# A change to a kernel

A Trainium2 kernel in Tile. Each change is traced through the code before it is run; then its result is given, and at the end why.

## The inputs

From the reference program:

~~~python
D_MODEL = 1024
BATCH = 1
SEQ = 256
DEPTH = 2
HEAD_DIM = 64
ROPE_THETA = 10000.0
NORM_EPS = 1e-6
D_FF = 4 * D_MODEL
Q_BLOCK = 128
A_HEADS = D_MODEL // (2 * HEAD_DIM)
IDX_HEADS = 4
DSA_TOPK = 256
B_HEADS = D_MODEL // (2 * HEAD_DIM)
B_KV_GROUPS = 2
CMP_BLOCK = 32
CMP_STRIDE = 16
CMP_HIDDEN = 256
SLC_BLOCK = 64
SLC_TOPN = 16
WINDOW = 512
C_HEADS = D_MODEL // (2 * HEAD_DIM)
EVEN_SPLITS = (A_HEADS * HEAD_DIM, HEAD_DIM, HEAD_DIM, IDX_HEADS * HEAD_DIM, HEAD_DIM, IDX_HEADS, B_HEADS * HEAD_DIM, 6 * B_KV_GROUPS * HEAD_DIM, 3 * B_HEADS)
EVEN_IN = sum(EVEN_SPLITS)
EVEN_MIX = (A_HEADS + B_HEADS) * HEAD_DIM
ODD_MIX = C_HEADS * 2 * HEAD_DIM
ODD_IN = 3 * ODD_MIX
N_MIXERS = 2
N_POOL_LAYERS = (DEPTH + 1) // 2
N_MOBA_LAYERS = DEPTH // 2
POOL_WINDOWS = (2, 4, 8, 16)
N_POOL_GROUPS = len(POOL_WINDOWS)
POOL_GROUP = D_MODEL // N_POOL_GROUPS
N_HEADS = D_MODEL // HEAD_DIM
MOBA_BLOCK = 256
MOBA_TOPK = 3
Q_CHUNK = 128
NUM_BUCKETS = 32
EPS = 1e-6
def setup_inputs(seed=0):
    out = dict(first_inputs(seed))
    for name, value in second_inputs(seed + 1).items():
        if name != "x":
            out[name + "_2"] = value
    return out
def setup_inputs(seed=0):
    import zlib
    import numpy as np
    out = dict(_drawn_inputs(seed))
    spreads = {}
    factors = {'even_cmp_pe': 8.0,
     'odd_lambda': 8.0,
     'norm_mix_2': 8.0,
     'norm_mlp_2': 4.654,
     'pool_scale_2': 4.25,
     'norm_final_2': 7.892,
     'rel_bias_2': 4.937}
    for name, (base, spread) in spreads.items():
        noise = np.random.default_rng([zlib.crc32(name.encode()), seed]).standard_normal(out[name].shape)
        drawn = base * np.exp(spread * noise) if base else spread * noise
        out[name] = jnp.asarray(drawn.astype(out[name].dtype))
    for name, factor in factors.items():
        out[name] = (out[name] * factor).astype(out[name].dtype)
    return out
~~~

## The kernel

This version passes the check below. Parts that the changes do not touch are left out, as marked.

~~~python
import math
from collections import deque
from contextlib import ExitStack
import concourse.bass as bass
import concourse.tile as tile
from concourse import mybir
from concourse._compat import with_exitstack
F32 = mybir.dt.float32
F32R = mybir.dt.float32r
BF16 = mybir.dt.bfloat16
I32 = mybir.dt.int32
AF = mybir.ActivationFunctionType
ALU = mybir.AluOpType
AX = mybir.AxisListType
D = 1024
T = 256
NK = 8
EPS = 1e-6
NEG = -1e30
LAMBDA_INIT = 0.8 - 0.6 * math.exp(-0.3)
C0_W = 476
K_ID, K_C, K_S, K_CM, K_M2, K_BM, K_SUM = 0, 128, 256, 384, 414, 798, 806
K_END = 838
V_MIX0, V_MIX1, V_MLP0, V_MLP1, V_FIN, V_MIX0B, V_MIX1B, V_MLP0B, V_MLP1B, V_PS, V_FINB = range(11)
PIECE, PIECE_ATT, RAW_RING, WP_RING = 1024, 512, 4, 3
AHEAD = 2
SUMS_AT, ROWS_AT, HID_AT, HOOK_AT = 9, 3, 10, 8
# ... lines 28 to 30 left out
TURN = ((1.46, 6.0), (0.0, 6.25), (0.0, 3.2))
OFF_RING = (("w1", 0, 0), ("w1", 0, 1), ("w1", 1, 0))
VEC_EVAC = ((), (0,), (0,))
ORDER0 = (("c", 0), ("c", 1), ("c", 3), ("c", 2), ("w1", 0), ("w1", 1), ("c", 4))
FILL0 = (0.0, 0.33, 5.4, 0.0)
CMP_WAIT = 1.02
QA_P = "am"
QB_P = "tm"
QI_P = "aa"
CMP_P = "tmpmam"
SCC_P = "am"
CPS_P = "ap"
ADD_QI = "GV"
ADD_QB = "GV"
ADD_QA = "GV"
ADD_D = "GG"
NSA_V = (6, 7, 9, 10, 11)
DSA_G = (2, 3, 4, 6, 7)
F_TOPK = 4.04
F_L0 = (3, (17, 0.3, 0.05), (22, 0.0, 0.74), (99, 0.0, 1.3))
F_DIFF = (2, (5, 1.4, 2.5), (15, 0.3, 0.6), (99, 0.6, 0.6))
TURN1 = (8.5, 1.64)
SUBLN_LAG = 2
F_MOBA = (2, (8, 0.48, 2.56), (16, 0.6, 0.6), (99, 0.6, 0.6))
class Background:
    def __init__(self):
        self.q = []
    def add(self, gen, front=False):
        e = [gen, 0.0]
        self.q.insert(0 if front else len(self.q), e)
        return e
    def elapse(self, us):
        for e in self.q:
            e[1] -= us
    def step(self):
# ... lines 66 to 80 left out
        return v
    def fill(self, us):
        while us > 0 and any(e[1] <= 0 for e in self.q):
            us -= self.step()
    def finish(self, e=None):
        while self.q if e is None else any(o is e for o in self.q):
            self.step()
@with_exitstack
def two_blocks_kernel(ctx: ExitStack, tc: tile.TileContext, A, out):
    nc = tc.nc
    ctx.enter_context(tc.manual_schedule())
    pool = lambda name, bufs, **k: ctx.enter_context(tc.tile_pool(name=name, bufs=bufs, **k))
    const = pool("const", 1)
    big = pool("big", 1)
    rawp = pool("rawp", RAW_RING)
# ... lines 96 to 99 left out
    PS = bass.MemoryType.PSUM
    acc_p = pool("acc_p", 4, space=PS)
    mm_p = pool("mm_p", 2, space=PS)
# ... lines 103 to 105 left out
    PP = dict(t=tp_p, p=pv_p, m=mm_p, a=acc_p)
    V, S, G, PE = nc.vector, nc.scalar, nc.gpsimd, nc.tensor
    bg = Background()
    fill = bg.fill
    def act(o, i, func=AF.Copy, **k):
        S.activation(o, i, func, **k)
    def tt(o, a, b, op, eng=None):
        (eng or V).tensor_tensor(o, a, b, op=op)
    def stt(o, a, s, b, op0, op1, **k):
        V.scalar_tensor_tensor(o, a, s, b, op0=op0, op1=op1, **k)
    def ts(o, a, s0, s1, op0, op1=None):
        if op1 is None:
            V.tensor_scalar(o, a, s0, None, op0=op0)
        else:
            V.tensor_scalar(o, a, s0, s1, op0=op0, op1=op1)
    def w2k(dt=F32, n=512, name="w2k"):
        return work.tile([128, n], dt, tag="w2k", name=name)
    def sm(n, tag, bufs=4):
        return small.tile([128, n], F32, tag=tag, bufs=bufs, name=tag)
    def att(n, name, dt=F32):
        return big.tile([128, n], dt, tag=name, name=name)
    def mm(ps, a, b, start, stop):
        PE.matmul(ps, a, b, start=start, stop=stop, skip_group_check=True)
    def mm3(ps, a, b, first, last):
        mm(ps, a[0], b[0], first, False)
        mm(ps, a[0], b[1], False, False)
        mm(ps, a[1], b[0], False, last)
    x = big.tile([128, NK, T], F32, name="x")
    xh = big.tile([128, NK, T + 2], F32R, name="xh")
    xl = big.tile([128, NK, T + 2], F32R, name="xl")
    vecs = const.tile([128, 11, 8], F32, name="vecs")
    kc = const.tile([128, K_END], F32, name="kc")
# ... lines 138 to 141 left out
    ones = const.tile([128, 128], F32, name="ones")
    pet = const.tile([128, 2, 16], F32, name="pet")
    w2t = const.tile([128, 2, 2, 64], F32, name="w2t")
    subg = const.tile([128, 1], F32, name="subg")
    bmod = const.tile([128, 96], F32, name="bmod")
    ccol = const.tile([128, 8], F32, name="ccol")
    cact = const.tile([128, D], F32, name="cact")
    mod = const.tile([128, 96], F32, name="mod")
    items = []
    def want(key, ap, n=2048):
        items.append((key, ap, n))
# ... lines 153 to 160 left out
    def want_mlp(name, up, down, o):
        for s in range(16 + AHEAD):
            if s < 16:
                want((name, "u", s), up[o + s])
            if s >= AHEAD:
                want((name, "d", s - AHEAD), down[o + s - AHEAD])
# ... lines 167 to 185 left out
    class Weights:
        def __init__(self):
            self.raw, self.hl = {}, {}
            self.cur = -1
            self.i = self.o = 0
            self.lows = deque()
            self.size = PIECE
            self.next = 0
            self.plain = [k[0] == "w1" for k, _, _ in items]
            self.off = {}
        def load(self):
            while self.next < len(items) and items[self.next][0] in OFF_RING:
                self.next += 1
            if self.next < len(items):
                i, (_, ap, n) = self.next, items[self.next]
                self.raw[i] = rawp.tile([128, 2048], F32, tag="raw", name="raw")
                nc.sync.dma_start(self.raw[i][:, :n], ap)
            self.next += 1
        def load_off(self, key, parts):
            i = next(i for i, it in enumerate(items) if it[0] == key)
            o = 0
            for t in parts:
                nc.sync.dma_start(t, items[i][1][:, o:o + t.shape[1]])
                o += t.shape[1]
            self.off[key] = parts
        def high(self):
# ... lines 212 to 217 left out
            if o == 0:
                self.hl[i] = (wp.tile([128, 2048], F32R, tag="whi", name="whi"),
                              wp.tile([128, 2048], F32R, tag="wlo", name="wlo"))
# ... lines 221 to 223 left out
        def low(self):
            i, o, e = self.lows.popleft()
            hi, lo = self.hl[i]
            tt(lo[:, o:e], self.raw[i][:, o:e], hi[:, o:e].bitcast(F32), ALU.subtract)
            if e == items[i][2]:
                del self.raw[i]
                self.load()
        def piece(self):
            self.high()
            if len(self.lows) > 1:
                self.low()
        def progress(self, frac):
            t = self.cur
            for _ in range(WP_RING - 1):
                t += 1
                while t < len(items) and self.plain[t]:
                    t += 1
            while self.i < len(items) and (self.i < t or (self.i == t and self.o < frac * items[t][2])):
                self.piece()
            if frac == 1.0:
                while self.lows:
                    self.low()
        def get(self, *key):
            self.cur += 1
            assert items[self.cur][0] == key, (items[self.cur][0], key)
            while self.i <= self.cur:
                self.high()
            while self.lows and self.lows[0][0] <= self.cur:
                self.low()
            self.hl.pop(self.cur - 1, None)
            if self.raw.pop(self.cur - 1, None) is not None:
                self.load()
            n = items[self.cur][2]
            if self.plain[self.cur]:
                ts_ = self.off.get(key) or [self.raw[self.cur]]
                m = ts_[0].shape[1] // 256
                return lambda k: ts_[k // m][:, k % m * 256:(k % m + 1) * 256]
            return [t[:, :n] for t in self.hl[self.cur]]
    W = Weights()
    class Modulation:
        def __init__(self):
            self.t, self.n = {}, 0
        def load(self, i):
            if i < 96:
                self.t[i] = gp.tile([128, D], F32, tag="graw", name="graw")
                nc.sync.dma_start(self.t[i], A["w_mod"][i])
        def start(self):
            t = sm(8, "silu", 1)
            act(t, ccol, AF.Exp, scale=-1.0)
            yield -1.0
            ts(t, t, 1.0, None, ALU.add)
            V.reciprocal(t, t)
            tt(t, t, ccol, ALU.mult)
            yield -1.5
            for h in range(2):
                act(cact[:, h * 512:(h + 1) * 512], as_rows(t[:, 4 * h:4 * h + 4], 4))
                yield 0.9
        def step(self):
            i = self.n
            if i < 96:
                self.n += 1
                raw = self.t.pop(i)
                stt(raw, raw, 1.0, cact, ALU.mult, ALU.mult, accum_out=mod[:, i:i + 1])
                self.load(i + 2)
    M = Modulation()
    def scaled_split(k, g):
        scaled_high(k, g)
        scaled_low(k, g)
    def scaled_high(k, g):
        act(xh[:, k, :T], x[:, k, :], AF.Copy, scale=g)
    def scaled_low(k, g):
        stt(xl[:, k, :T], x[:, k, :], g, xh[:, k, :T].bitcast(F32), ALU.mult, ALU.subtract)
    def rsqrt(ss, n, scale):
        v = sm(8, "rs_v")[:, :n]
        ts(v, ss, scale, EPS, ALU.mult, ALU.add)
        return rsqrt_of(v, n)
    def rsqrt_of(v, n):
        t = sm(8, "rs_t")[:, :n]
        y = sm(8, "rs_y")[:, :n]
        ts(t.bitcast(I32), v.bitcast(I32), 1, None, ALU.logical_shift_right)
        ts(y.bitcast(I32), t.bitcast(I32), -1.0, float(0x5f3759df), ALU.mult, ALU.add)
        ts(v, v, -0.5, None, ALU.mult)
        for _ in range(3):
            tt(t, y, y, ALU.mult)
            tt(t, t, v, ALU.mult)
            stt(y, t, 1.5, y, ALU.add, ALU.mult)
        return y
    def ps_tile(p, name):
        return p.tile([128, 512], F32, tag={acc_p: "acc", mm_p: "mm", tp_p: "tp", pv_p: "pv"}[p], name=name)
    def as_rows(r, n, p=tp_p):
        ps = ps_tile(p, "rw")
        for i in range(n):
            PE.transpose(ps[:, i * 128:(i + 1) * 128], r[:, i:i + 1].to_broadcast([128, 128]), ident)
        return ps[:, :n * 128]
    def pair(j):
        return x[:, 2 * j:2 * j + 2, :].rearrange("p a t -> p (a t)")
    class Stats:
        def __init__(self, w=None, p=tp_p, join=True):
            self.ps, self.w, self.sq, self.p, self.join = None, w, {}, p, join
            self.m = 1 if w is None else w.shape[2]
        def square(self, j):
            self.sq[j] = w2k(name="sq")
            act(self.sq[j], pair(j), AF.Square)
            if j and self.join and self.w is None:
                self.add(j, G)
                if j == 3:
                    tt(self.sq[0][:, :T], self.sq[0][:, :T], self.sq[0][:, T:], ALU.add, G)
        def add(self, j, eng):
            tt(self.sq[0], self.sq[0], self.sq.pop(j), ALU.add, eng)
        def sum(self, j):
# ... lines 334 to 341 left out
            for i in range(1 if joined else 2):
                wk = ones[:, 0:1] if self.w is None else self.w[:, 2 * j + i, :]
                for b in range(2):
                    mm(self.ps[:, b * m:(b + 1) * m], sq[:, i * T + b * 128:i * T + (b + 1) * 128], wk,
                       first and i == 0 and b == 0, not self.sq and (joined or i == 1))
        def sums(self):
            for j in range(4):
                self.sum(j)
        def cols(self):
            return self.ps[:, :2 * self.m]
        def rstd(self, name):
            y = small.tile([128, 2], F32, tag=name, bufs=1, name=name)
            V.tensor_copy(y, rsqrt(self.cols(), 2, 1.0 / D))
            return y
    def run(gen, at=None):
        n = 0
        while True:
            try:
                next(gen)
            except StopIteration as e:
                return e.value
            n += 1
            if at and n in at:
                at[n]()
    def g_tok(key, w):
        ps = [acc_p.tile([128, 512], F32, tag="acc", name="pj") for _ in range(2)]
        m = min(NK, 2048 // w)
        for it in range(NK // m):
            hi, lo = (t.rearrange("p (k n) -> p k n", k=m) for t in W.get(*key, it))
            for kk in range(m):
                k = m * it + kk
                for b in range(2):
                    sl = slice(b * 128, (b + 1) * 128)
                    mm3(ps[b][:, :w], (xh[:, k, sl], xl[:, k, sl]), (hi[:, kk, :], lo[:, kk, :]),
                        k == 0, k == NK - 1)
                    W.progress((2 * kk + b + 1) / (2 * m))
                    yield 0.65 * w / 512
        return ps
    def g_ch(*key, pools=None, shift=False):
        hi, lo = (t.rearrange("p (k m n) -> p k m n", k=8, m=2) for t in W.get(*key))
        if shift:
            ps = [ps_tile(p, "pc") for p in pools]
            n = T + 2
            dst = [t[:, :n] for t in ps]
        else:
            ps = ps_tile(pools or mm_p, "pc")
            n = T
            dst = [ps[:, m * T:(m + 1) * T] for m in range(2)]
        for k in range(NK):
            for m in range(2):
                mm3(dst[m], (hi[:, k, m, :], lo[:, k, m, :]), (xh[:, k, :n], xl[:, k, :n]),
                    k == 0 and (shift or m == 0), k == NK - 1)
                W.progress((2 * k + m + 1) / 16)
                yield 0.33
        return ps
    class Gather:
        def __init__(self, n):
            self.n, self.i = n, 0
            self.ps = None
        def gen(self, key, parts):
            hi, lo = (t.rearrange("p (k m n) -> p k m n", k=2, m=8) for t in W.get(*key))
            if self.ps is None:
                self.ps = [acc_p.tile([128, 512], F32, tag="acc", name="dn") for _ in range(4)]
# ... lines 405 to 413 left out
    def shifted(ps, rb, scale, o):
        t = w2k(name="sc")
        bias = sm(2, "bias")
        for m in range(2):
            sl = slice(m * T, (m + 1) * T)
            tt(t[:, sl], ps[m][:, :T], rb, ALU.mult)
            ts(bias[:, m:m + 1], ps[m][:, T:T + 1], scale or 1.0, None, ALU.mult)
        for m in range(2):
            sl = slice(m * T, (m + 1) * T)
            act(o[:, sl], t[:, sl], AF.Identity if scale else AF.Relu, bias=bias[:, m:m + 1], scale=scale or 1.0)
    def mlp(name, st, shift, hook=lambda s, part: None):
# ... lines 425 to 427 left out
        def sums():
            st.sums()
            R["r"] = rsqrt(st.cols(), 2, 1.0 / D)
        def rows():
            rb = R["rb"] = att(T, "rb")
            V.tensor_copy(rb, as_rows(R["r"], 2, acc_p))
            hidden(0)
        def hidden(s):
            ps = P.pop(s)
            r = w2k(name="r")
            if shift:
                shifted(ps, R["rb"], None, r)
            else:
                stt(r.rearrange("p (a t) -> p a t", a=2), ps.rearrange("p (a t) -> p a t", a=2), 0.0, b2(R["rb"]),
                    ALU.max, ALU.mult)
            hh = w2k(F32R, name="hh")
            act(hh, r, AF.Square)
            act(r, r, AF.Square)
            parts[s] = (hh, r)
        def lower(s):
            hh, r = parts[s]
            hl = w2k(F32R, name="hl")
            tt(hl, r, hh.bitcast(F32), ALU.subtract)
            parts[s] = [(hh[:, i * T:(i + 1) * T], hl[:, i * T:(i + 1) * T]) for i in range(2)]
        P = {}
        for s in range(16 + AHEAD):
            if s < 16:
                if shift:
                    pools = (acc_p, acc_p) if s == 2 else (tp_p, pv_p) if s % 2 else (mm_p, mm_p)
                else:
                    pools = pv_p if s == 2 else mm_p
                at = {1: {SUMS_AT: sums}, 2: {ROWS_AT: rows, HID_AT: lambda: (lower(0), hidden(1))}}
                at = at.get(s, {HOOK_AT: lambda: hook(s, 0)})
                P[s] = run(g_ch(name, "u", s, pools=pools, shift=shift), at)
                if s >= 2:
                    hidden(s)
# ... lines 464 to 471 left out
    def b2(r):
        return r[:, None, :].to_broadcast([128, 2, T])
    def rope(ps, c0, nh, Ct, St, o, eng=G, mul=V):
        v = ps[:, c0:c0 + nh * 64].rearrange("p (h d) -> p h d", d=64)
        t1 = w2k(name="t1")[:, :nh * 64].rearrange("p (h d) -> p h d", d=64)
        t2 = w2k(name="t2")[:, :nh * 64].rearrange("p (h d) -> p h d", d=64)
        tt(t1, v, Ct[:, None, :].to_broadcast([128, nh, 64]), ALU.mult, mul)
        tt(t2[:, :, 0:32], v[:, :, 32:64], St[:, None, 0:32].to_broadcast([128, nh, 32]), ALU.mult, mul)
        tt(t2[:, :, 32:64], v[:, :, 0:32], St[:, None, 32:64].to_broadcast([128, nh, 32]), ALU.mult, mul)
        tt(o.rearrange("p (h d) -> p h d", d=64), t1, t2, ALU.add, eng)
    def transposes(srcs, dst, p=tp_p):
        for i in range(0, len(srcs), 2):
            n = min(2, len(srcs) - i)
            ps = ps_tile(p, "tps")
            for j in range(n):
                for b in range(2):
                    PE.transpose(ps[:, j * T + b * 128:j * T + (b + 1) * 128], srcs[i + j][b], ident)
            act(dst[:, i * T:(i + n) * T], ps[:, :n * T])
    def scale_p(p, r, eng=V):
        eng.tensor_scalar(p[:, 0:256], p[:, 0:256], r[:, 1:2], None, op0=ALU.mult)
        eng.tensor_scalar(p[:, 256:384], p[:, 256:384], r[:, 0:1], None, op0=ALU.mult)
    class Unit:
        def __init__(self, q, k, tb, norm=None, fin=None, vec_evac=False, before=None, eng=V):
            self.q, self.k, self.tb, self.norm, self.fin = q, k, tb, norm, fin
            self.vec_evac, self.before, self.eng = vec_evac, before, eng
        def scores(self):
            ps = self.ps = mm_p.tile([128, 512], F32, tag="mm", name="sc")
            mm(ps[:, 0:256], self.q[:, 128:256], self.k, True, True)
            mm(ps[:, 256:384], self.q[:, 0:128], self.k[:, 0:128], False, True)
        def top(self):
            self.p = w2k(name="p")
            self.nm = sm(2, "nm")
            for i, (sl, b) in enumerate(zip((slice(256, 384), slice(0, 256)), self.tb)):
                V.tensor_tensor_reduce(self.p[:, sl], self.ps[:, sl], b, -1.0, 3e38, ALU.add, ALU.min,
                                       self.nm[:, i:i + 1])
        def exp(self):
            self.l = sm(2, "l")
            for i, sl in enumerate((slice(256, 384), slice(0, 256))):
                act(self.p[:, sl], self.p[:, sl], AF.Exp, scale=-1.0, bias=self.nm[:, i:i + 1],
                    accum_out=self.l[:, i:i + 1])
        def normalise(self):
            r = sm(2, "r")
            V.reciprocal(r, self.l)
            if self.norm is None:
                scale_p(self.p, r, self.eng)
            else:
                self.p = self.norm(self.p, r)
        def transpose(self):
            self.tps = None
            if self.p is not None:
                p = self.p
                ps = self.tps = tp_p.tile([128, 512], F32, tag="tp", name="pT")
                PE.transpose(ps[:, 0:128], p[:, 256:384], ident)
                PE.transpose(ps[:, 128:256], p[:, 0:128], ident)
                PE.transpose(ps[:, 256:384], p[:, 128:256], ident)
        def evac(self):
            if self.tps is not None:
                self.pT = w2k(name="pTs")
                if self.vec_evac:
                    V.tensor_copy(self.pT[:, 0:384], self.tps[:, 0:384])
                else:
                    act(self.pT[:, 0:384], self.tps[:, 0:384])
    post = deque()
    def attend(units, d, *fs):
        n = len(units)
        assert d >= 2
        for i in range(n + d + 1):
            f1, f2 = next(f[1:] for f in fs if i < f[0])
            if i < n:
                if units[i].before:
                    units[i].before()
                units[i].scores()
                bg.elapse(0.75)
            fill(f1)
            if d <= i < n + d:
                units[i - d].transpose()
                bg.elapse(0.35)
            if i < n:
                units[i].top()
            if d <= i < n + d:
                units[i - d].evac()
            if i < n:
                units[i].exp()
            if 1 <= i <= n:
                units[i - 1].normalise()
            if post:
                post.popleft()()
            if i > d and units[i - d - 1].fin:
                units[i - d - 1].fin(units[i - d - 1])
                bg.elapse(0.7)
            fill(f2)
        while post:
            post.popleft()()
            fill(f1 + f2)
    def pv_pair(ps, pTs, vs, first, last):
        for i in range(2):
            mm(ps[64 * i:64 * i + 64, 0:T], vs[i][0], pTs[i][:, 0:256], first, False)
        for i in range(2):
            mm(ps[64 * i:64 * i + 64, 128:256], vs[i][1], pTs[i][:, 256:384], False, last)
    def o_split(ps, oh, ol):
        act(oh, ps)
        tt(ol, ps, oh.bitcast(F32), ALU.subtract)
        return oh, ol
    def o_tiles():
        return [big.tile([128, 4, T], F32R, tag=t, name=t) for t in ("opA", "opB")]
# ... lines 577 to 579 left out
    def tok_tabs(r):
        tabs = small.tile([128, 4, 2, 64], F32, tag="tabs", bufs=1, name="tabs")
        for b in range(2):
            for i, (t, f) in enumerate(((ropeC, 1.0), (ropeS, 1.0), (ropeC, 0.125), (ropeS, 0.125))):
                ts(tabs[:, i, b, :], t[:, b, :], r[:, b:b + 1], f, ALU.mult, ALU.mult)
        return tabs
    def rope8(ps, tabs, t0, add="GG"):
        ro = []
        for b in range(2):
            o = w2k(name="ro")
            rope(ps[b], 0, 8, tabs[:, t0, b, :], tabs[:, t0 + 1, b, :], o, V if add[b] == "V" else G)
            ro.append(o)
        return lambda n0, n1: [[ro[b][:, 128 * i:128 * i + 128] for b in range(2)] for i in range(n0, n1)]
# ... lines 593 to 596 left out
    W.raw[0] = rawp.tile([128, 2048], F32, tag="raw", name="raw")
# ... lines 598 to 602 left out
    W.raw[1] = rawp.tile([128, 2048], F32, tag="raw", name="raw")
# ... lines 604 to 623 left out
    for ps in run(g_tok(("c", 0), C0_W)):
# ... lines 625 to 630 left out
    wi = small.tile([128, 2, 4], F32, tag="wi", bufs=1, name="wi")
    gate = small.tile([128, 2, 24], F32, tag="gate", bufs=1, name="gate")
# ... lines 633 to 635 left out
    kct = small.tile([128, 32], F32, tag="kct", bufs=1, name="kct")
# ... lines 637 to 639 left out
    tops = att(1024, "dv1")
    sc, selw, pct = tops[:, 0:384], tops[:, 384:768], tops[:, 768:1024]
    qb = att(1024, "dq0")
    qa = att(1024, "dk0")
    vsw_osw = att(1024, "dv0")
    vsw = vsw_osw[:, 0:512].rearrange("p (b d) -> p b d", b=2)
    L, late = {}, []
    osw = [l0[:, 1152 + 256 * c:1408 + 256 * c] for c in range(3)] + [vsw_osw[:, 512:768]]
    def g_turned(ps, t0, dst, flag, lead, wait, pools, add):
        if lead:
            yield -lead
        t = rope8(ps, L["tabs"], t0, add)
        yield -wait
        for i in range(2):
            transposes(t(2 * i, 2 * i + 2), dst[i], pools[i])
            yield 0.44
        L[flag] = True
    halves_of = lambda t: (t[:, 0:512], t[:, 512:1024])
    def g_main():
        hps = None
        for key in ORDER0[1:]:
            if key[0] == "w1":
                c = key[1]
                while not L.get("X"):
                    yield -0.3
                if hps is None:
                    hps = mm_p.tile([128, 512], F32, tag="mm", name="hps")
                for it in range(2):
                    w1 = W.get(*key, it)
                    for kk in range(8):
                        k = 8 * it + kk
                        j = 32 * (k % 4)
                        mm(hps[j:j + 32, c * 256:(c + 1) * 256], L["X"][c][:, 32 * k:32 * k + 32],
                           w1(kk), c == 0 and k < 4, k >= 12)
                        W.progress((kk + 1) / 8)
                        if k % 4 == 3:
                            yield 0.43
                if c:
                    L["cmp"] = bg.add(g_cmp(hps), True)
                continue
            c = key[1]
            ps = yield from g_tok(key, 256 if c == 3 else 512)
            if c == 1:
                bg.add(g_turned(ps, 0, (qi, l0[:, 512:1024]), "qi", *TURN[0], [PP[c] for c in QI_P], ADD_QI), True)
                W.load_off(("w1", 0, 0), [z_raw[:, 2048:4096]])
                W.load_off(("w1", 0, 1), [gp.tile([128, D], F32, tag="graw", name="graw") for _ in range(2)])
                W.load_off(("w1", 1, 0), [att(1024, t) for t in ("opA", "opB")])
            elif c == 3:
# ... lines 688 to 693 left out
    def g_prep():
        yield -PREP0
        kik = work.tile([128, 512], F32, tag="w2k", name="kik")
# ... lines 697 to 701 left out
        for c, src in ((0, L["kcr"]), (1, L["vct"])):
            dd = work.tile([128, 512], F32, tag="w2k", name="dd")
# ... lines 704 to 713 left out
        for c in range(2):
# ... lines 715 to 720 left out
            X = xw[:, 512 * c:512 * c + 512].rearrange("p (k m) -> p k m", k=16)[:, :, 0:30].rearrange(
# ... lines 722 to 731 left out
        L["X"] = Xs
    def g_cmp(hps):
        act(gate, gate, AF.Exp, scale=-1.0)
        ts(gate, gate, 1.0, None, ALU.add)
        V.reciprocal(gate, gate)
        hsb = w2k(name="hsb")
        act(hsb, hps)
        yield -1.0 * CMP_WAIT
        htp = ps_tile(PP[CMP_P[0]], "htp")
        for f in range(4):
            mm(htp[:, 32 * f:32 * f + 32], hsb[:, 128 * f:128 * f + 128], kc[:, K_SUM:K_SUM + 32], f == 0, True)
        hv = lambda t: t[:, 0:128].rearrange("p (a n) -> p a n", a=4)[:, :, 0:30]
        hx = w2k(name="hx")
# ... lines 745 to 760 left out
        for g in range(2):
            for f in range(2):
                mm(cps[half_rows[g], 0:15], w2t[:, 0, f, :], hx[:, 32 * f + 15 * g:32 * f + 15 * g + 15],
                   f == 0, f == 1)
        V.tensor_copy(kct[:, 0:15], cps[:, 0:15])
        vps = ps_tile(PP[CMP_P[2]], "vps")
        for f in range(2):
            mm(vps[0:120, 0:64], hrep[:, f].rearrange("p g j n -> p (g j n)"), w2t[:, 1, f, :], f == 0, f == 1)
        tt(vcz[0:120], vps[0:120, None, 0:64].to_broadcast([120, 8, 64]),
           kc[0:120, K_BM:K_BM + 8, None].to_broadcast([120, 8, 64]), ALU.mult)
# ... lines 771 to 775 left out
        for g in range(2):
            rows = half_rows[g]
            ps = ps_tile(PP[SCC_P[g]], "scc")
            for j in range(4):
                mm(ps[32 * j:32 * j + 32, 0:T], kct[rows, :], qb[rows, j * T:(j + 1) * T], True, True)
            act(st_[:, g * T:(g + 1) * T], ps[:, 0:T])
        yield 0.9
        yield -1.0 * CMP_WAIT
        ps = ps_tile(PP[CMP_P[3]], "scT")
# ... lines 785 to 806 left out
        ps = ps_tile(PP[CMP_P[4]], "pcT")
# ... lines 808 to 819 left out
    def compressed(ps, c, first):
        for g in range(2):
            mm(ps[half_rows[g], 0:T], vcz[0:120, c + 4 * g, :], pct[0:120, 0:T], first, True)
    bg.add(g_main())
    fill(FILL0[0])
# ... lines 825 to 834 left out
        ps, r = proj0[b], rt[:, b:b + 1]
# ... lines 836 to 840 left out
        ps, r = proj0[b], rt[:, b:b + 1]
# ... lines 842 to 850 left out
    topb = small.tile([128, 384], F32, tag="topb", bufs=1, name="topb")
    dsa_bias = topb[:, 256:384], topb[:, 0:256]
    def g_top():
# ... lines 854 to 857 left out
        for h in range(4):
            rows = half_rows[h % 2]
            q = qi[rows, (h // 2) * T:(h // 2 + 1) * T]
            ps = mm_p.tile([128, 512], F32, tag="mm", name="sci")
            mm(ps[:, 0:256], q[:, 128:256], ki[rows, :], True, True)
            mm(ps[:, 256:384], q[:, 0:128], ki[rows, 0:128], False, True)
            rl = w2k(name="rl")
            act(rl[:, 0:384], ps[:, 0:384], AF.Relu)
            yield 0.65
            yield -1.0
            for b, sl in ((1, halves[0]), (0, halves[1])):
                if h == 0:
                    ts(sc[:, sl], rl[:, sl], wi[:, b, 0:1], None, ALU.mult)
                else:
                    stt(sc[:, sl], rl[:, sl], wi[:, b, h:h + 1], sc[:, sl], ALU.mult, ALU.add)
        tt(sc[:, 128:384], sc[:, 128:384], m2[:, 128:384], ALU.add)
        src = sc
        for it in range(8):
            m8 = [sm(8, "m8") for _ in halves]
# ... lines 877 to 882 left out
        for sl in halves:
            tt(selw[:, sl], selw[:, sl], sc[:, sl], ALU.is_equal)
            stt(topb[:, sl], selw[:, sl], NEG, m2[:, sl], ALU.mult, ALU.add)
        L["bias"] = True
# ... lines 887 to 892 left out
    def part(c, ps, oh, ol):
        parts[c] = o_split(ps, oh, ol)
        if c % 2:
            i = next(outs)
            assert i == c // 2
            bg.add(ga.gen(("out0", i), [parts[c - 1], parts[c]]))
    def nsa_units():
        us = []
        O = {}
        for c in range(4):
            for i, kk in ((1, ks), (2, kw)):
                for g in range(2):
                    def norm(p, r, c=c, g=g, i=i):
                        tt(r, r, gv[:, :, c + 4 * g, i], ALU.mult, G)
                        scale_p(p, r, V if 4 * c + 2 * (i - 1) + g in NSA_V else G)
                        return p
                    def fin(u, c=c, i=i):
                        if i == 1:
                            O[c] = pv_p.tile([128, 512], F32, tag="pv", name="o")
                        ps = O[c]
                        o = (i - 1) * 128
                        pv_pair(ps, [u.peer.pT, u.pT],
                                [[vsw[:, b, o + 64 * g:o + 64 * g + 64] for b in range(2)] for g in range(2)],
                                i == 1, False)
                        if i == 2:
                            if L.get("pct"):
                                compressed(ps, c, False)
                                part(c, ps[:, :T], opA[:, c, :], opB[:, c, :])
                            else:
# ... lines 922 to 925 left out
                    if g:
                        u.peer = us[-1]
                    us.append(u)
        return us
    def dsa_units():
        us = []
        for c in range(4):
            for g in range(2):
                def fin(u, c=c):
                    ps = pv_p.tile([128, 512], F32, tag="pv", name="o")
                    pv_pair(ps, [u.peer.pT, u.pT], [[va[:, b, :] for b in range(2)]] * 2, True, True)
                    part(4 + c, ps[:, :T], xh[:, c, :T], xl[:, c, :T])
# ... lines 938 to 944 left out
    def sparse_ready():
        while not L.get("bias") or not L.get("qa"):
            bg.step()
        if L.get("silu") is None:
            L["silu"] = bg.add(M.start(), True)
    attend(nsa_units() + dsa_units(), *F_L0)
    bg.finish()
    def res_plain(ga, g, st):
        for j in range(5):
            if j < 4:
                tt(pair(j), ga.ps[j], pair(j), ALU.add)
                for k in (2 * j, 2 * j + 1):
                    scaled_high(k, g[:, k:k + 1])
                st.square(j)
            if j:
                for k in (2 * j - 2, 2 * j - 1):
                    scaled_low(k, g[:, k:k + 1])
        return st
    def mod_step(s, part):
        if s > 2 and (part < 2 or s % 2):
            M.step()
    M.load(0)
    M.load(1)
    g = mlp("mlp0", res_plain(ga, vecs[:, V_MLP0, :], Stats(p=acc_p)), False, mod_step)
    st2 = res_plain(g, vecs[:, V_MIX1, :], Stats())
    lamt = w2k(name="lamt")[:, 0:256].rearrange("p (a d) -> p a d", a=4)
# ... lines 971 to 973 left out
    L = {}
    def g_d(half, j):
        ps = yield from g_tok(("d", half, j), 512)
        if j == 2:
            for b in range(2):
                act(dT[half, "v"][:, b * 512:(b + 1) * 512], ps[b], AF.Copy, scale=L["rt"][:, b:b + 1])
            return
        t = rope8(ps, L["tabs"], 2 - 2 * j, ADD_D)
        yield -TURN1[0]
        dst = dT[half, "qk"[j]]
        transposes(t(0, 2), dst[:, 0:512])
        yield 0.44
# ... lines 986 to 993 left out
    TB = att(4096, "z").rearrange("p (h j) -> p h j", h=16)
    def t5_bias():
        ps = tp_p.tile([128, 512], F32, tag="tp", name="t5")
        mm(ps[0:16, 0:384], rbt, oht[0], True, True)
        tv = w2k(name="tv")
        tt(tv[0:16, 0:384], ps[0:16, 0:384], oht[1][0:16, :], ALU.add)
        tdr = dram.tile([16, 128, 384], F32, name="tdr")
        G.dma_start(tdr, tv[0:16, None, 0:384].to_broadcast([16, 128, 384]))
        G.dma_start(TB, bass.AP(tensor=tdr.tensor, offset=tdr.offset + 127,
                                ap=[[383, 128], [128 * 384, 16], [1, 256]]))
# ... lines 1004 to 1023 left out
    def diff_units(half):
        us = []
        vd = dT[half, "v"].rearrange("p (b d) -> p b d", b=2)
        B = {}
        def subln(hp):
            osb, sq = B[hp]
            def d1():
                ps = pv_p.tile([128, 512], F32, tag="pv", name="oss")
                for i in range(4):
                    mm(ps[:, i:i + 1], sq[:, i * 128:(i + 1) * 128], ones[:, 0:1], i == 0, True)
                B["r", hp] = rsqrt(ps[:, 0:4], 4, 1.0 / 128)
            def d2():
                stt(osb, osb, gsub, as_rows(B["r", hp], 4), ALU.mult, ALU.mult)
                oh, ol = (t[:, 2 * hp:2 * hp + 2, :T] for t in ((opA, opB) if half == 0 else (xh, xl)))
                o3 = osb.rearrange("p (a t) -> p a t", a=2)
                act(oh, o3)
                tt(ol, o3, oh.bitcast(F32), ALU.subtract)
                oparts.append([(oh[:, i, :], ol[:, i, :]) for i in range(2)])
                bg.add(ga.gen(("out1", 2 * half + hp), oparts[-1]))
            post.append(d1)
            post.extend([lambda: None] * SUBLN_LAG)
            post.append(d2)
        for h in range(4):
            for c in range(2):
                def norm0(p, r, key=h):
                    for sl, i in ((slice(0, 256), 1), (slice(256, 384), 0)):
                        act(p[:, sl], p[:, sl], AF.Copy, scale=r[:, i:i + 1])
                    B["p", key] = p
                    return None
                def norm1(p, r, key=h):
                    p0 = B.pop(("p", key))
                    nl = sm(2, "nl")
                    ts(nl, r, nlam, None, ALU.mult)
                    for sl, i in ((slice(0, 256), 1), (slice(256, 384), 0)):
                        stt(p0[:, sl], p[:, sl], nl[:, i:i + 1], p0[:, sl], ALU.mult, ALU.add)
                    return p0
                def fin(u, h=h):
# ... lines 1061 to 1063 left out
                    osb, sq = B[hp]
                    if half:
                        bg.finish(rest[2])
                    ps = pv_p.tile([128, 512], F32, tag="pv", name="o")
                    mm(ps[:, 0:T], vd[:, 0, h * 128:(h + 1) * 128], u.pT[:, 0:256], True, False)
                    mm(ps[:, 128:256], vd[:, 1, h * 128:(h + 1) * 128], u.pT[:, 256:384], False, True)
                    act(osb[:, hh * T:(hh + 1) * T], ps[:, 0:T])
                    act(sq[:, hh * T:(hh + 1) * T], ps[:, 0:T], AF.Square)
                    if hh:
                        subln(hp)
                rows = half_rows[c]
                us.append(Unit(dT[half, "q"][rows, h * T:(h + 1) * T], dT[half, "k"][rows, h * T:(h + 1) * T], causal,
                               norm=norm1 if c else norm0, fin=fin if c else None,
                               before=(lambda: bg.finish(rest[1])) if half else None))
        return us
    post.append(t5_bias)
    attend(diff_units(0) + diff_units(1), *F_DIFF)
    bg.finish()
    fw = small.tile([128, 8, 2], F32, tag="fw", bufs=1, name="fw")
# ... lines 1083 to 1087 left out
    def mods_of(l):
        ml = mod[:, 48 * l:48 * l + 48]
        tt(ml, ml, bmod[:, 48 * l:48 * l + 48], ALU.add)
        m = ml.rearrange("p (s k) -> p s k", k=8)
        a1, a2 = sm(8, f"a1_{l}", 1), sm(8, f"a2_{l}", 1)
        stt(a1, m[:, 1, :], 1.0, vecs[:, V_MIX0B + l, :], ALU.add, ALU.mult)
        stt(a2, m[:, 4, :], 1.0, vecs[:, V_MLP0B + l, :], ALU.add, ALU.mult)
        return a1, m[:, 0, :], m[:, 2, :], a2, m[:, 3, :], m[:, 5, :]
    MM = {}
    ga1, gps = sm(8, "ga1", 1), sm(8, "gps", 1)
    srh, srl = (t.rearrange("p a t -> p (a t)").rearrange("p (k n) -> p k n", k=8) for t in o_tiles())
    def mods0(s, part):
        mod_step(s, part)
        if s == 14 and part == 1:
            MM[0] = mods_of(0)
            a1, sh1, g1 = MM[0][:3]
            tt(ga1, a1, vecs[:, V_FIN, :], ALU.mult)
            tt(gps, g1, vecs[:, V_PS, :], ALU.mult)
            act(srh, sh1[:, :, None].to_broadcast([128, 8, 128]))
            tt(srl, sh1[:, :, None].to_broadcast([128, 8, 128]), srh.bitcast(F32), ALU.subtract)
    def mods1(s, part):
        mod_step(s, part)
        if s == 15 and part == 2:
            MM[1] = mods_of(1)
    g = mlp("mlp1", res_plain(ga, vecs[:, V_MLP1, :], Stats(p=acc_p)), False, mods0)
    def shift_cols(sh):
        sh2 = sh[:, :, None].to_broadcast([128, 8, 2])
        act(xh[:, :, T:], sh2)
        tt(xl[:, :, T:], sh2, xh[:, :, T:].bitcast(F32), ALU.subtract)
# ... lines 1117 to 1130 left out
    _, _, _, a2, sh2, g2 = MM[0]
    stf = res_plain(g, ga1, Stats(fw, p=acc_p))
    hi, lo = (t.rearrange("p (g k n) -> p g k n", g=4, k=2) for t in W.get("pool"))
    z = [att(1024, f"d{n}0") for n in "qk"]
    zps, zsh = [], []
    def z_products(gg):
        zps.append([ps_tile(p, "zp") for p in ((mm_p, mm_p), (tp_p, pv_p))[gg]])
        for e in range(2):
            g_ = 2 * gg + e
            for kk in range(2):
                k = 2 * g_ + kk
                for b in range(2):
                    sl = slice(b * 128, (b + 1) * 128)
                    mm3(zps[gg][b][:, e * 256:(e + 1) * 256], (xh[:, k, sl], xl[:, k, sl]),
                        (hi[:, g_, kk, :], lo[:, g_, kk, :]), e == 0 and kk == 0, kk == 1)
    def z_shift(gg):
        ps = ps_tile(acc_p, "zs")
        for e in range(2):
            g_ = 2 * gg + e
            for kk in range(2):
                k = 2 * g_ + kk
                mm3(ps[:, e * 256:(e + 1) * 256], (srh[:, k, :], srl[:, k, :]),
                    (hi[:, g_, kk, :], lo[:, g_, kk, :]), e == 0 and kk == 0, kk == 1)
        zsh.append(w2k(name="zsh"))
        act(zsh[gg], ps)
# ... lines 1156 to 1168 left out
    rw = w2k(name="rw")[:, :T]
    act(rw, as_rows(r4, 2, acc_p))
    z_shift(1)
    for k in range(4, NK):
        tt(x[:, k, :], x[:, k, :], rw, ALU.mult, G)
    for gg in range(2):
        for b in range(2):
            stt(z[b][:, gg * 512:(gg + 1) * 512], zps[gg][b], r4[:, 2 + b:3 + b], zsh[gg], ALU.mult, ALU.add)
        if gg == 0:
            for k in range(4):
                stt(x[:, k, :], x[:, k, :], vecs[:, V_FIN, k:k + 1], rw, ALU.mult, ALU.mult)
    yps = [ps_tile(p, "yp") for p in (acc_p, acc_p, acc_p, tp_p)]
    for j in range(4):
        for i in range(2):
            o = (2 * j + i) * 128
            pm = pmt[j // 2][:, j % 2, :]
            mm(yps[j][:, i * T:i * T + 144], z[0][:, o:o + 128], pm[:, 0:144], i == 0, False)
            mm(yps[j][:, i * T + 128:(i + 1) * T], z[1][:, o:o + 128], pm[:, 144:272], False, True)
    g = mlp("mlp2", res_gated(yps, gps, a2, sh2, Stats(p=acc_p)), True, mods1)
    a1, sh1, g1, a2, sh2, _ = MM[1]
    st = res_gated(g.ps, g2, a1, sh1, Stats(p=acc_p))
    opA, opB = o_tiles()
    dT = {(h, n): att(1024, f"d{n}{h}") for h in range(2) for n in "qkv"}
    R = {}
    def sums():
        st.sums()
        R["r"] = rsqrt(st.cols(), 2, 1.0 / D)
    def rows():
        R["rb"] = att(T, "rb")
        V.tensor_copy(R["rb"], as_rows(R["r"], 2, acc_p))
    mn = {}
    def normed_in_place(k):
        if k < NK:
            t = mn[k] = w2k(name="mn")[:, :T]
            stt(t, x[:, k, :], a1[:, k:k + 1], R["rb"], ALU.mult, ALU.mult)
            act(xh[:, k, :T], t, AF.Identity, bias=sh1[:, k:k + 1])
        if k:
            stt(xl[:, k - 1, :T], mn.pop(k - 1), sh1[:, k - 1:k], xh[:, k - 1, :T].bitcast(F32),
                ALU.add, ALU.subtract)
    pools = ((mm_p, mm_p), (tp_p, pv_p), (acc_p, acc_p), (acc_p, acc_p))
    P = []
    for w in range(2):
        for i in range(2):
            n = 2 * w + i
            at = {1: {SUMS_AT: sums}, 2: {ROWS_AT: rows},
                  3: {2 * k + 2: lambda k=k: normed_in_place(k) for k in range(NK)}}.get(n)
            P.append(run(g_ch("qk", 0, w, i, pools=pools[n], shift=True), at))
            if n >= 2:
                for m in ((0, 1, 2) if n == 2 else (3,)):
                    shifted(P[m], R["rb"], 1.0 if m // 2 else 0.125,
                            dT[0, "qk"[m // 2]][:, m % 2 * 512:(m % 2 + 1) * 512])
    normed_in_place(NK)
    def g_qk(half):
        for w in range(2):
            for i in range(2):
                ps = yield from g_ch("qk", half, w, i)
                act(dT[half, "qk"[w]][:, i * 512:(i + 1) * 512], ps, AF.Copy, scale=1.0 if w else 0.125)
    def g_v(half):
        ps = yield from g_tok(("v", half), 512)
        for b in range(2):
            act(dT[half, "v"][:, b * 512:(b + 1) * 512], ps[b])
    e = [bg.add(t) for t in (g_v(0), g_qk(1), g_v(1))]
    bg.finish(e[0])
    ga = Gather(4)
    parts = []
    def moba_units(half):
        us = []
        vd = dT[half, "v"].rearrange("p (b d) -> p b d", b=2)
        oh, ol = (opA, opB) if half == 0 else (xh, xl)
        for c in range(4):
            for g in range(2):
                def fin(u, c=c):
                    bg.finish(e[2 * half])
                    ps = pv_p.tile([128, 512], F32, tag="pv", name="o")
                    pv_pair(ps, [u.peer.pT, u.pT],
                            [[vd[:, b, (2 * c + g) * 64:(2 * c + g + 1) * 64] for b in range(2)] for g in range(2)],
                            True, True)
                    parts.append(o_split(ps[:, :T], oh[:, c, :T], ol[:, c, :T]))
                    if c % 2:
                        i = 2 * half + c // 2
                        bg.add(ga.gen(("o2", i), parts[2 * i:2 * i + 2]))
                rows = half_rows[g]
                u = Unit(dT[half, "q"][rows, c * T:(c + 1) * T], dT[half, "k"][rows, c * T:(c + 1) * T],
                         (TB[:, 8 * half + 2 * c + g, 128:256], TB[:, 8 * half + 2 * c + g, :]), fin=fin if g else None, vec_evac=g in VEC_EVAC[2],
                         before=(lambda: bg.finish(e[1])) if half else None)
                if g:
                    u.peer = us[-1]
                us.append(u)
        return us
    attend(moba_units(0) + moba_units(1), *F_MOBA)
    bg.finish()
    g = mlp("mlp3", res_gated(ga.ps, g1, a2, sh2, Stats(p=acc_p)), True)
    st = Stats(p=acc_p, join=False)
    g2 = MM[1][5]
    xgs = [w2k(name="xg") for _ in range(4)]
    xt = [[ps_tile(p, "xt") for p in ps] for ps in ((mm_p, mm_p), (tp_p, pv_p))]
    for j in range(4):
        for k in (2 * j, 2 * j + 1):
# ... lines 1267 to 1289 left out
def _consts():
# ... lines 1291 to 1297 left out
    C = np.concatenate([cos, cos], 1).reshape(2, 128, 64).transpose(1, 0, 2)
# ... lines 1299 to 1327 left out
def _arrays(i):
    import numpy as np
    c = np.ascontiguousarray
    def vec(a):
        return a.reshape(8, 128).T
    def up(w):
        return w.reshape(8, 128, -1, 2, 128).transpose(2, 1, 0, 3, 4).reshape(-1, 128, 2048)
    def rows(w):
        return w.reshape(-1, 2, 128, 1024).transpose(0, 2, 1, 3).reshape(-1, 128, 2048)
    def tok(w, m=2):
        n = w.shape[1]
        return w.reshape(m, 8 // m, 128, n).transpose(0, 2, 1, 3).reshape(m, 128, 8 // m * n)
    k, t5, pm = _consts()
    A = {"consts": k, "t5": t5, "pool_m": pm}
# ... lines 1342 to 1383 left out
def kernel(**inputs):
    import numpy as np
    import concourse.bacc as bacc
    from concourse.bass_utils import run_bass_kernel_spmd
    arrays = _arrays({n: np.asarray(a) for n, a in inputs.items()})
    nc = bacc.Bacc("TRN2", target_bir_lowering=False, num_devices=1)
    A, feed = {}, {}
    for n, a in arrays.items():
        feed[f"in_{n}_dram"] = a
        A[n] = nc.dram_tensor(f"in_{n}_dram", a.shape, mybir.dt.from_np(a.dtype), kind="ExternalInput").ap()
    out = nc.dram_tensor("out_0_dram", (2, 128, D), F32, kind="ExternalOutput").ap()
# ... lines 1395 to 1400 left out
~~~

## The check

Each version is built for the chip and then run in the instruction-level simulator with its race detector on. The run must end, and the outputs must be finite and agree with the reference within bounds. A version can fail by a data race, a semaphore race, a deadlock, NaN or inf, wrong values, a read of memory that it has not written, or a refusal by the build. The simulator fills memory that was never written with NaN and refuses most reads of bytes that still belong to an earlier tile. Tile gives a tile its slot at its first write; tiles of one tag take their slots in the order in which the code first writes them, while other ready work may be reordered; a deadlock over slots is found when the kernel is built.

## Change 1, to the kernel above

~~~diff
--- before.py
+++ after.py
@@ -494,10 +494,14 @@
         def __init__(self, q, k, tb, norm=None, fin=None, vec_evac=False, before=None, eng=V):
             self.q, self.k, self.tb, self.norm, self.fin = q, k, tb, norm, fin
             self.vec_evac, self.before, self.eng = vec_evac, before, eng
-        def scores(self):
-            ps = self.ps = mm_p.tile([128, 512], F32, tag="mm", name="sc")
-            mm(ps[:, 0:256], self.q[:, 128:256], self.k, True, True)
-            mm(ps[:, 256:384], self.q[:, 0:128], self.k[:, 0:128], False, True)
+        def scores(self, other):
+            us = self, other
+            for u in us:
+                u.ps = mm_p.tile([128, 512], F32, tag="mm", name="sc")
+            for u in us:
+                mm(u.ps[:, 0:256], u.q[:, 128:256], u.k, True, True)
+            for u in us:
+                mm(u.ps[:, 256:384], u.q[:, 0:128], u.k[:, 0:128], False, True)
         def top(self):
             self.p = w2k(name="p")
             self.nm = sm(2, "nm")
@@ -537,17 +541,19 @@
         assert d >= 2
         for i in range(n + d + 1):
             f1, f2 = next(f[1:] for f in fs if i < f[0])
-            if i < n:
-                if units[i].before:
-                    units[i].before()
-                units[i].scores()
-                bg.elapse(0.75)
+            pair = units[i:i + 2] if i % 2 == 0 else []
+            for u in pair:
+                if u.before:
+                    u.before()
             fill(f1)
+            if pair:
+                pair[0].scores(pair[1])
+                bg.elapse(0.5)
             if d <= i < n + d:
                 units[i - d].transpose()
                 bg.elapse(0.35)
-            if i < n:
-                units[i].top()
+            for u in pair:
+                u.top()
             if d <= i < n + d:
                 units[i - d].evac()
             if i < n:
~~~

### Trace

1. The diff, in order.
 - `scores(self, other)`: two `mm_p` tiles (tag "mm") per call. Four matmuls in the order u0 main, u1 main, u0 second, u1 second, into `[128, 512]` F32 tiles of one bank each.
 - `attend`, head of the loop: `pair = units[i:i + 2]` on even `i`. Both `before()` calls come first, then `fill(f1)`, then the pair's scores, with `bg.elapse(0.5)` once per pair in place of 0.75 per unit.
 - `attend`, tops: `for u in pair: u.top()`, so two `w2k` "p" tiles and two `sm(2, "nm")` tiles come on an even trip and none on an odd one. `exp`, `normalise`, `transpose` and `evac` stay one unit per trip.

2. Indices of `pair`. `moba_units(0) + moba_units(1)` gives 16 units, and both diff halves together also give 16. `nsa_units()` gives 4·2·2 = 16 and `dsa_units()` loops 4·2. Trip 0 takes units 0 and 1; trip 1 has an empty pair; trip 14 takes 14 and 15. On an even trip with `i >= n` the slice is `[]`, and `if pair:` guards it. With even n, `pair[1]` always exists. No index error.

3. Does a unit's state exist when it is read? `units[i].exp()` on trip 1 reads `self.p` and `self.nm` of unit 1, written by `u.top()` on trip 0. `normalise` on trip 2 reads `units[1].l`, written by `exp` on trip 1. `self.ps` is set as `u.ps` before `top` reads it. Every name is set in time. For "nm", `sm` has 4 buffers; after the trip-2 tops, nm of units 1, 2 and 3 can be needed at most, so four suffice.

4. Matmul flags and banks. Each tile has its own bank. The main matmul has start True and the second False, on columns 256:384, which the main matmul did not write. By the Trainium skill's PSUM page, `first_mm` clears bits over the whole bank in the quadrants written, so the second matmul finds clear bits and overwrites. Interleaving u0 and u1 does not mix banks. In moba the two operands start at `half_rows[0]` and `half_rows[1]`. Those look like different row tiles, and that page warns only of different row tiles in one bank, while these are two banks. Closed by one tile per unit.

5. Slots of tag "mm". The line is `mm_p = pool("mm_p", 2, space=PS)`: two slots. A pair alone: u0 takes one and u1 takes the other; both are freed by the two `V.tensor_tensor_reduce` calls of each `top`. The next pair on trip 2 waits for Vector work issued on trip 0, earlier in the code. A pair alone therefore closes without a cycle.

6. Question: can another "mm" tile be open, started but not finished, when a pair's scores are issued? The other users of the tag in background work are:
 - `g_top`: `ps = mm_p.tile(... name="sci")` is written and read by `act(rl[:, 0:384], ...)` before the next yield. Never open across a yield.
 - `g_main`: `hps = mm_p.tile(...)` is written over several `yield 0.43` trips and read in `g_cmp` by `act(hsb, hps)`. Open across yields. Whether that falls inside the first `attend` depends on `fill` calls in omitted lines; left undecided here.
 - `g_ch` with no `pools`: `ps = ps_tile(pools or mm_p, "pc")`, with a `yield 0.33` after each `mm3`. Open across 16 yields, and read only afterwards.

7. The last user by hand, in moba. `e = [bg.add(t) for t in (g_v(0), g_qk(1), g_v(1))]`, then `bg.finish(e[0])`. `W.get` asserts the key order, so the weights are fetched in one fixed order, and `g_v(0)` is finished before `attend` starts. `g_qk(1)` holds four `g_ch` runs of 16 yields at 0.33, about 21 us of work.

 `attend(..., *F_MOBA)` has d = 2 and for i < 8 uses f1 = 0.48, f2 = 2.56. The body of `step` is partly left out, but `fill` shows that it loops while `us > 0` and some entry is due, subtracting what `step` returns. Entries start with 0.0, so they are due.

8. Trip 0. Units 0 and 1 are of half 0, so `before` is None. `fill(0.48)` now runs before the scores: one step returns 0.33, leaving 0.15; a second leaves −0.18. If queue order serves `g_qk(1)`, its first `g_ch` has written two `mm3` groups (k = 0, m = 0 and 1) into an "mm" tile, slot X. Fourteen yields remain, and the reader `act(dT[half, "qk"[w]]..., ps, ...)` comes after them.

 Now `pair[0].scores(pair[1])`. u0's main matmul takes slot Y. u1's main matmul is the first write of the second tile and needs a third slot. X is released only after the `act`, which needs the remaining `g_ch` matmuls; these are later in the code on TensorE. Y is released after `units[0].top()`, which reads `ps[:, 256:384]`, written by u0's second matmul, which stands after u1's main matmul on TensorE.

9. Can the order be escaped? The Trainium skill's TensorE page says matmuls stay in program order and only LDWEIGHTS is pulled ahead. `tc.manual_schedule()` is in force, so the code's order is the order at hand, and neither the later `g_ch` matmuls nor u0's second matmul can pass u1's stalled one. Both release paths lie behind the waiting instruction, which makes a cycle.

10. Could the omitted part of `step` serve `g_v(1)` first and avoid it? `g_v(1)` would call `W.get("v", 1)`, and the assertion on the next key guards against running ahead of the `qk` fetches; the list of wants is omitted, but the order of `e` matches queue order. Later trips give the same result: with about 3 us of fill per trip and 5.3 us per `g_ch`, a tile is open at most pair starts before trip 8. Why was one tile per trip fine? With X held, unit i takes Y, and `top` frees Y before unit i + 1's scores. That needs one slot only, which the change doubles.

11. Remaining places. `g_d` uses `acc_p` through `g_tok`, so the diff attend does not hold an "mm" tile through it. If `hps` is open during the first attend, the same cycle occurs earlier, at the sparse units. The `w2k` pool's buffer count is in omitted lines, so the extra live "p" tile cannot be counted; nothing rests on it.

12. Weighing. Indices, names, "nm" slots and accumulation flags close. The open `g_ch` tile of `g_qk(1)` plus two score tiles makes three live tiles on two "mm" slots, with both releases behind the waiting matmul on TensorE. That does not depend on timing, and a cycle over slots is found when the kernel is built. The forecast is a deadlock, reached in the moba attend at the latest and possibly earlier through `hps`.

Verdict before the run: it deadlocks (chance of passing: 5 in 100).

### Result

The version deadlocked.

~~~text
DeadlockException: Deadlock detected!
Tile sc_10176 (needed by I-10178, InstMatmult from kernel.py::128) is waiting for a slot of tag 'mm' of pool 'mm_p' (bufs=2); all of that tag's slots are held by pc_10165, sc_10175.
Tile raw_10248 (needed by I-10249, InstDMACopy from kernel.py::202) is waiting for a slot of tag 'raw' (without tag= or offset=, a tile's tag is its name) of pool 'rawp' (bufs=4); all of that tag's slots are held by raw_10074, raw_10125, raw_10161, raw_9961.
If the tiles on a line above must be live at the same time, raise bufs= for their tag or give some of them another tag.
  line 1401, in kernel: with tile.TileContext(nc) as tc:
~~~

## Trying a fix

Steps 8 and 9 found it: `pc_10165` is the open `g_ch` tile, `sc_10175` the pair's first, and `sc_10176` the third on bufs=2; the raw line follows. Giving `g_qk` tiles from `acc_p` leaves both "mm" slots to each pair, whose interleaving stays.

~~~diff
--- before.py
+++ after.py
@@ -1228,5 +1228,5 @@
         for w in range(2):
             for i in range(2):
-                ps = yield from g_ch("qk", half, w, i)
+                ps = yield from g_ch("qk", half, w, i, pools=acc_p)
                 act(dT[half, "qk"[w]][:, i * 512:(i + 1) * 512], ps, AF.Copy, scale=1.0 if w else 0.125)
     def g_v(half):
~~~

No open background tile then holds "mm" in the moba attend. `acc_p` has four slots: `g_v(0)` has finished, and the key order of `W.get` keeps `g_v(1)` with two and the gather with four behind `g_qk(1)`. The message names only moba tiles, so `hps` likely closed before any pair. The risk is a fault in the simulated run, which was never reached; it weighs little. Chance of passing: 84 in 100.

The patched version passed the check.

The run passes, not on a chip, and bears out the patch, which cures the fault and keeps the pairing; `g_qk` now shares the four `acc_p` slots. "The message names only moba tiles" is false: it also names `raw` tiles of `rawp`. "the raw line follows" is likely, and the key order rests on a left-out list of wants. `hps` stays in `mm_p`, open across yields; this build did not stall there.

## Why change 1 failed

The deciding rule comes from the message and the code: a waiter never gets a slot when each tile that holds one can be released only by work that is queued behind that waiter or needs such work. Before the change, one score tile per trip left a spare slot, and both of its matmuls were issued before any other claim on the tag, so its `top` could free it.

On a chip. The build stops while the instructions are being ordered, so no program exists and nothing reaches a chip.

The trace in hindsight. The forecast was right, and steps 7 to 9 decided it.

Step 3's bound on "nm" holds: unit 0's `exp` is done before the trip-2 tops, since `V.reciprocal` in its `normalise` stands before them on Vector. Unit 1's `exp` may still be pending, so at most three of four buffers are needed.

Step 6's list of background users of "mm" is incomplete. `g_cmp` takes such tiles too, for "scc" with g = 1 through `SCC_P = "am"` and for "scT" through `CMP_P[3]`, and `g_turned` likely takes one through `QA_P = "am"` and `QB_P = "tm"`, whose calls are in left-out lines. The message names none of them.

Step 10's call `W.get("v", 1)` is inexact, since `g_tok` calls `W.get(*key, it)` with a third part in the key; nothing rests on it. Steps 8 and 10 rested on the left-out body of `step` for queue order, and step 9 took `manual_schedule` to keep code order; the result agrees with both. Step 11's doubt over `hps` is not what the message reports, and the patched version passed with that tile still in `mm_p`.

To carry over. When a change makes a step claim more slots of a tag at once, count every tile of that tag that background generators can hold open across yields at that point. Where these and the new tiles together exceed `bufs`, check that enough of the held tiles, the step's own included, can be released without work that stands behind the waiting claim.
